# A change to a kernel

A Trainium2 kernel in raw Bass. Each change is traced through the code before it is run; then its result is given, and at the end why.

## The inputs

From the reference program:

~~~python
D_MODEL = 1024
BATCH = 1
SEQ = 1024
DEPTH = 1
GRID_W = 64
CTX_LEN = 256
HEAD_DIM = 64
ATTN_WIDTH = D_MODEL // 2
N_Q_HEADS = ATTN_WIDTH // HEAD_DIM
N_KV_HEADS = N_Q_HEADS // 4
Q_PER_KV = N_Q_HEADS // N_KV_HEADS
KV_WIDTH = N_KV_HEADS * HEAD_DIM
WINDOW = 128
BLOCK = 128
ROPE_BASE = 10000.0
RWKV_WIDTH = D_MODEL // 2
RWKV_HEAD_DIM = 64
RWKV_HEADS = RWKV_WIDTH // RWKV_HEAD_DIM
DECAY_LORA = 32
ICLR_LORA = 32
GATE_LORA = 96
RWKV_IN_WIDTH = 3 * RWKV_WIDTH + DECAY_LORA + ICLR_LORA + GATE_LORA
SHORT_CONV = 3
N_BRANCHES = 2
IN_WIDTH = ATTN_WIDTH + 2 * KV_WIDTH + RWKV_IN_WIDTH + N_BRANCHES * D_MODEL
D_FF = 4 * D_MODEL
N_MOD = 6
NORM_EPS = 1e-6
LNX_EPS = 1e-5 * RWKV_HEAD_DIM
IN_SPLITS = [ATTN_WIDTH, ATTN_WIDTH + KV_WIDTH, ATTN_WIDTH + 2 * KV_WIDTH,
             ATTN_WIDTH + 2 * KV_WIDTH + RWKV_IN_WIDTH]
DEPTH_2 = 2
SGU_HEADS = 4
SGU_HEAD_DIM = 64
SGU_W = SGU_HEADS * SGU_HEAD_DIM
CHUNK = 128
FNET_GROUPS = 4
FNET_GROUP_DIM = 64
V_DIM = 128
def setup_inputs(seed=0):
    out = dict(first_inputs(seed))
    for name, value in second_inputs(seed + 1).items():
        if name != "x":
            out[name + "_2"] = value
    return out
def setup_inputs(seed=0):
    import zlib
    import numpy as np
    out = dict(_drawn_inputs(seed))
    spreads = {}
    factors = {'ctx': 4.329,
     'norm1_g': 3.337,
     'sink': 64.0,
     'decay_w0': 3.139,
     'decay_w2': 3.361,
     'k_k': 8.0,
     'k_a': 2.74,
     'lnx_w': 8.0,
     'lnx_b': 8.0,
     'ctx_2': 7.539,
     'c_ctx_2': 3.0,
     'b_ada_2': 4.355,
     'sgu_norm_2': 8.0,
     'b_sgu_2': 8.0,
     'q_lora_norm_2': 8.0,
     'kv_lora_norm_2': 8.0,
     'q_norm_2': 8.0,
     'k_norm_2': 8.0}
    for name, (base, spread) in spreads.items():
        noise = np.random.default_rng([zlib.crc32(name.encode()), seed]).standard_normal(out[name].shape)
        drawn = base * np.exp(spread * noise) if base else spread * noise
        out[name] = jnp.asarray(drawn.astype(out[name].dtype))
    for name, factor in factors.items():
        out[name] = (out[name] * factor).astype(out[name].dtype)
    return out
~~~

## The kernel

This version passes the check below. Parts that the changes do not touch are left out, as marked.

~~~python
from contextlib import ExitStack
import numpy as np
import concourse.bass as bass
from concourse import mybir
F32 = mybir.dt.float32
I32 = mybir.dt.int32
U32 = mybir.dt.uint32
F32R = mybir.dt.float32r
ALU = mybir.AluOpType
ACT = mybir.ActivationFunctionType
AX = mybir.AxisListType
P = 128
D = 1024
KT = D // P
L = 1024
C = 256
T = L + C
# ... lines 18 to 30 left out
    def sb(self, name, shape, dt=F32):
        return self.stack.enter_context(self.nc.sbuf_tensor(f"{self.name}_{name}", shape, dt))
    def ps(self, name, shape, dt=F32):
        return self.stack.enter_context(self.nc.psum_tensor(f"{self.name}_{name}", shape, dt))
    def sem(self, name):
        self.sems.append(self.nc.alloc_semaphore(name=f"{self.name}_{name}"))
        return self.sems[-1]
    def slots(self, name, n=2):
        return [self.sem(f"{name}{b}") for b in range(n)]
# ... lines 40 to 45 left out
    def __init__(self, eng, sem, i=None, per=0):
        self.eng, self.sem, self.i, self.per, self.n = eng, sem, i, per, 0
# ... lines 48 to 74 left out
    def multiply(self, pe, b, ordinal, rhs, kt, spans, ps, rows=P):
        pe.wait_ge(self.split_done[b], ordinal + 1)
        for c, (t0, n) in enumerate(spans):
# ... lines 78 to 87 left out
            def _(act):
                for k in range(x.shape[1]):
                    nc.scalar.activation(hi[:, k], x[:, k], ACT.Copy).then_inc(hi_done, 1)
            @block.vector
            def _(dve):
                for k in range(x.shape[1]):
                    dve.wait_ge(hi_done, k + 1)
                    nc.vector.tensor_tensor(lo[:, k], x[:, k], hi[:, k].bitcast(F32), ALU.subtract)
# ... lines 96 to 101 left out
        self.mod, self.banks, self.pt, self.slots = mod, banks, pt, len(banks)
# ... lines 103 to 105 left out
        self.rows = s.sb("mod_rows", [2, 6 * D])
# ... lines 107 to 153 left out
        ps, pt = s.ps("ps", [P, 3, 512]), s.ps("pt", [P, 512])
# ... lines 155 to 157 left out
            def _(sp):
                m.load_small(sp)
                m.load(sp)
            @block.scalar
            def _(act):
                m.silu(act)
                with act.Fori(0, m.STEPS // m.slots) as i:
                    for b in range(m.slots):
                        m.read_out(act, b, i)
            @block.tensor
            def _(pe):
                pe.wait_ge(m.silu_done, 1)
                with pe.Fori(0, m.STEPS // m.slots) as i:
                    for b in range(m.slots):
                        m.multiply(pe, b, i)
                m.turn(pe)
            @block.vector
            def _(dve):
                m.add_bias(dve)
# ... lines 177 to 179 left out
        rows = s.sb("rows", [P, 2, D])
        ps = s.ps("ps", [P, 2, KT, P])
# ... lines 182 to 185 left out
            def _(sp):
                with sp.Fori(0, TURNS) as i:
                    for b in range(2):
                        sp.wait_ge(turned[b], i)
                        sp.dma_start(rows[:, b], src[bass.ds((i * 2 + b) * P, P), :]).then_inc(full[b], 16)
            @block.gpsimd
            def _(pool):
                for to, dram in beside:
                    pool.dma_start(to, dram).then_inc(others_loaded, 16)
                if beside:
                    pool.wait_ge(others_loaded, 16 * len(beside))
# ... lines 197 to 206 left out
            def _(act):
                with act.Fori(0, TURNS) as i:
                    act.wait_ge(turned[0], i + 1)
                    nc.scalar.activation(dst[:, :, bass.ds(i * 2 * P, P)], ps[:, 0], ACT.Copy).then_inc(free[0], 1)
            @block.vector
            def _(dve):
                with dve.Fori(0, TURNS) as i:
                    dve.wait_ge(turned[1], i + 1)
                    nc.vector.tensor_copy(dst[:, :, bass.ds(i * 2 * P + P, P)], ps[:, 1]).then_inc(free[1], 1)
def norm_modulate(nc, name, ones, groups, g_vec=None):
    spans = [(n, c0, min(512, gr[2] - c0)) for n, gr in enumerate(groups) for c0 in range(0, gr[2], 512)]
    with Stage(nc, name) as s:
# ... lines 219 to 226 left out
        ps = s.ps("ps", [P, len(spans), 512])
        g_loaded, squared, summed, mean_done = s.sem("g"), s.sem("squared"), s.sem("summed"), s.sem("mean")
# ... lines 229 to 232 left out
            def _(sp):
                if g_vec is not None:
                    with nc.allow_non_contiguous_dma("a vector into columns"):
                        sp.dma_start(g[:], g_vec.rearrange("(k p) -> p k", p=P)).then_inc(g_loaded, 16)
# ... lines 237 to 262 left out
            def _(pe):
                for m, (n, c0, w) in enumerate(spans):
                    for k in range(KT):
                        pe.wait_ge(squared, m * KT + k + 1)
                        nc.tensor.matmul(ps[:, m, 0:w], ones, sq[:, (m * KT + k) % 2, 0:w], start=(k == 0),
                                         stop=(k == KT - 1)).then_inc(summed, 1)
# ... lines 269 to 311 left out
            def _(sp):
                sp.dma_start(by_tiles(dram), src).then_inc(stored, 16)
                sp.wait_ge(stored, 16)
def load_matrix(nc, name, dram, dst):
    with Stage(nc, name) as s:
        loaded = s.sem("loaded")
        with nc.Block() as block:
            @block.sync
            def _(sp):
                sp.dma_start(dst[:], dram).then_inc(loaded, 16)
                sp.wait_ge(loaded, 16)
# ... lines 323 to 329 left out
        ps = s.ps("ps", [P, 3, 512])
        pr = s.ps("pr", [P, 2, 512])
        pv = s.ps("pv", [P, 2, 512])
        loaded, mul_done = s.sem("loaded"), s.slots("mul")
# ... lines 334 to 353 left out
            def _(pool):
                for m in range(NT):
                    w.split(pool, m % 2, m // 2, full=32 * (m // 2 + 1) if m < 4 else 80)
# ... lines 357 to 410 left out
        ps = s.ps("ps", [P, 2, 2, 512])
# ... lines 412 to 415 left out
            def _(sp):
                with sp.Fori(0, NT // 2) as i:
                    for b in range(2):
                        w.load(sp, b, i, by_tiles(w_gl)[:, :, bass.ds(i * (2 * P) + b * P, P)])
            @block.gpsimd
            def _(pool):
                with pool.Fori(0, NT // 2) as i:
                    for b in range(2):
                        w.split(pool, b, i)
            @block.tensor
            def _(pe):
                with pe.Fori(0, NT // 2) as i:
                    for b in range(2):
                        pe.wait_ge(ps_free[b], i)
                        w.multiply(pe, b, i, h, KT, LAT, ps[:, b])
# ... lines 431 to 447 left out
        ps = s.ps("ps", [P, 2, 3, 512])
# ... lines 449 to 469 left out
            def _(pool):
                with pool.Fori(0, 7) as i:
                    for b in range(2):
                        w.split(pool, b, i)
# ... lines 474 to 540 left out
        loaded, padded, ready = s.sem("loaded"), s.sem("padded"), s.sem("ready")
# ... lines 542 to 550 left out
            def _(sp):
                sp.dma_start(window[:], cst["window"]).then_inc(loaded, 16)
                sp.dma_start(sk[:], sink.partition_broadcast(P)).then_inc(loaded, 16)
# ... lines 554 to 674 left out
def prepare_recurrence(nc, name, cst, rkv, lora_a, lora_b, k_k, gate_g2, kk_dram, lora_in, g_dram):
    units = [(m, t0, n) for m in range(4) for t0, n in CHUNKS]
    with Stage(nc, name) as s:
# ... lines 678 to 681 left out
        ps, pg = s.ps("ps", [P, 2, 512]), s.ps("pg", [P, 2, 2, 512])
        loaded, scaled, squared, summed, clamped = (s.sem("loaded"), s.sem("scaled"), s.sem("squared"),
                                                    s.sem("summed"), s.sem("clamped"))
# ... lines 685 to 772 left out
RCH = 64
HALF_E = 0.5 * float(np.exp(-0.5))
def recurrence(nc, name, eye, masks, reset, lora_w, ka, rkv, kk, lora_in, S, y, turns, first_token, w):
# ... lines 776 to 778 left out
    PE = Order([("gb",), ("gk",), ("tb",), ("tv",), ("m0",)] + [(x, lv) for lv in range(1, LEVELS) for x in "tx"] +
               [e for c in cs for e in [("rhs", c), ("u", c)] + [("y", c)] * emit_y + [("s", c)]])
# ... lines 781 to 790 left out
    with Stage(nc, name) as s:
# ... lines 792 to 810 left out
        def tiles(bank):
            return bank.rearrange("p (s i) -> p s i", i=RCH)
        with nc.Block() as block:
# ... lines 814 to 928 left out
            def _(act):
# ... lines 930 to 947 left out
                def turn(i, final):
                    for d in dirs:
                        b = w[d]
                        act.wait_ge(pe_done[d], PE.at(i, "tb"))
                        nc.scalar.activation(b["tok"][:, 0:2], banks[d][:, 0:2].rearrange(
                            "p q (s t) -> p q s t", t=RCH), ACT.Copy).then_inc(act_done[d], 1)
                        act.wait_ge(pe_done[d], PE.at(i, "tv"))
                        nc.scalar.activation(b["tok"][:, 2], tiles(banks[d][:, 2]), ACT.Copy).then_inc(act_done[d], 1)
                    for lv in range(1, LEVELS):
                        for d in dirs:
                            act.wait_ge(pe_done[d], PE.at(i, "t", lv))
                            nc.scalar.activation(w[d]["t"], tiles(banks[d][:, 0]), ACT.Copy).then_inc(act_done[d], 1)
# ... lines 960 to 965 left out
                    for c in cs:
# ... lines 967 to 970 left out
                        for d in dirs:
                            act.wait_ge(pe_done[d], PE.at(i, "u", c))
                            nc.scalar.activation(w[d]["x"][:, 0, slots_of(d, c)], tiles(banks[d][:, 1, 0:4 * RCH]),
                                                 ACT.Copy, scale=-1.0).then_inc(act_done[d], 1)
                all_turns(act, prepare, turn)
            @block.vector
            def _(dve):
# ... lines 978 to 992 left out
                def queries(i, ahead, d):
# ... lines 994 to 996 left out
                    for q, src in enumerate((kk[:, :, t], rkv[:, 0:4, t])):
                        last = nc.vector.tensor_tensor(b["kr"][:, :, :, q], src.rearrange("p m (h i) -> p m h i", i=RCH),
                                                       b["e"][:, 1 - q].rearrange("p m (h i) -> p m h i", i=RCH),
                                                       ALU.mult)
                    last.then_inc(dve_ahead[d], 1)
# ... lines 1002 to 1006 left out
                def turn(i, final):
# ... lines 1008 to 1020 left out
                    for d in dirs:
# ... lines 1022 to 1026 left out
                        nc.vector.scalar_tensor_tensor(b["x"][:, 0], tiles(banks[d][:, 3]), -1.0, eyes,
                                                       ALU.mult, ALU.add).then_inc(dve_done[d], 1)
                    for lv in range(1, LEVELS):
                        for d in dirs:
# ... lines 1031 to 1033 left out
                            own = b["x"][:, q:2].rearrange("p q s i -> p q (s i)")
# ... lines 1035 to 1097 left out
def run_recurrences(nc, name, cst, ident, rkv, kk, kk_dram, lora_in, decay_w0, decay_w2, iclr_a0, iclr_a2, k_a, y):
    with Stage(nc, name) as s:
# ... lines 1100 to 1112 left out
        with Stage(nc, name + "_init") as s2:
# ... lines 1114 to 1117 left out
            with nc.Block() as block:
                @block.gpsimd
                def _(pool):
                    nc.gpsimd.memset(lora_w[:], 0.0).then_inc(started, 1)
                @block.sync
                def _(sp):
# ... lines 1124 to 1126 left out
                    for h in range(2):
                        sp.dma_start(eye[64 * h:64 * h + 64], cst["ident"][0:64, 0:64]).then_inc(eye_loaded, 16)
# ... lines 1129 to 1134 left out
                    for d in range(2):
                        sp.wait_ge(mask_read, d)
                        sp.dma_start(masks32, cst["masks"][:, d]).then_inc(mask_loaded[d], 16)
# ... lines 1138 to 1155 left out
def recurrence_outputs(nc, name, cst, rkv, lora_in, iclr_a0, iclr_a2, k_a, r_k, lnx_w, lnx_b, g_dram, y, yr_dram,
# ... lines 1157 to 1159 left out
    with Stage(nc, name) as s:
# ... lines 1161 to 1165 left out
        pm, pv, pb, pa = s.ps("pm", [P, 512]), s.ps("pv", [P, 512]), s.ps("pb", [P, 512]), s.ps("pa", [P, 2, 512])
        loaded, zeroed, g_loaded, vec_done = s.sem("loaded"), s.sem("zeroed"), s.slots("g_loaded"), s.sem("vec")
# ... lines 1168 to 1173 left out
        px, py = s.ps("px", [P, 2, 512]), s.ps("py", [P, 512])
# ... lines 1175 to 1177 left out
        with nc.Block() as block:
            @block.gpsimd
            def _(pool):
                nc.gpsimd.memset(lora_w[:], 0.0).then_inc(zeroed, 1)
                side.load_small(pool)
                side.load(pool)
            @block.sync
            def _(sp):
# ... lines 1186 to 1188 left out
                sp.dma_start(ones64[:], cst["ones64"]).then_inc(loaded, 16)
# ... lines 1190 to 1205 left out
            def _(pe):
                pe.wait_ge(loaded, 144)
                for q, (m, c) in enumerate(units):
# ... lines 1209 to 1216 left out
                    nc.tensor.matmul(pm[:], ones64[:], y[:, m, t], start=True, stop=True).then_inc(mean_done, 1)
# ... lines 1218 to 1246 left out
            def _(dve):
# ... lines 1248 to 1250 left out
                nc.vector.tensor_scalar(vec[:, 5], vec[:, 0], -1.0, 2.0, ALU.mult, ALU.add).then_inc(vec_done, 1)
                dve.wait_ge(vec_done, 2)
                for q, (m, c) in enumerate(units):
# ... lines 1254 to 1259 left out
                    chain(nc.vector.tensor_scalar(th[:, p, 0], th[:, p, 0], vec[:, 4, m:m + 1], vec[:, 5, m:m + 1],
                                                  ALU.mult, ALU.add))
# ... lines 1262 to 1265 left out
                    nc.vector.tensor_scalar(rs[:, p], pv[:], 1.0 / HD, LNX_EPS, ALU.mult, ALU.add
# ... lines 1267 to 1273 left out
                    chain(nc.vector.tensor_tensor(yn[:, p], yn[:, p], bon[:, p], ALU.add))
# ... lines 1275 to 1279 left out
def project(nc, name, source, tiles, kt, rhs, spans, read_out):
    with Stage(nc, name) as s:
        ps = s.ps("ps", [P, 2, len(spans), 512])
        ps_full, ps_free = s.slots("ps_full"), s.slots("ps_free")
        w = SplitWeights(nc, s, kt, ps_full, 1)
        with nc.Block() as block:
            @block.sync
            def _(sp):
                with sp.Fori(0, tiles // 2) as i:
                    for b in range(2):
                        w.load(sp, b, i, source(i * 2 + b))
            @block.gpsimd
            def _(pool):
                with pool.Fori(0, tiles // 2) as i:
                    for b in range(2):
                        w.split(pool, b, i)
            @block.tensor
            def _(pe):
                with pe.Fori(0, tiles // 2) as i:
                    for b in range(2):
                        pe.wait_ge(ps_free[b], i)
                        w.multiply(pe, b, i, rhs, kt, spans, ps[:, b])
            @block.vector
            def _(dve):
                with dve.Fori(0, tiles // 2) as i:
                    for b in range(2):
                        dve.wait_ge(ps_full[b], i + 1)
                        read_out(i * 2 + b, ps[:, b]).then_inc(ps_free[b], 1)
# ... lines 1308 to 1311 left out
def add_gated(nc, *parts):
    def read_out(m, banks):
        for x, gate, t0, n in parts:
            own = flat(x[:, bass.ds(m, 1), 0:n])
            last = nc.vector.scalar_tensor_tensor(own, flat(banks)[:, t0:t0 + n], gate[:, bass.ds(m, 1)], own,
                                                  ALU.mult, ALU.add)
        return last
    return read_out
def merge_branches(nc, name, ya, yr, w_attn, w_rwkv, gates_dram, out):
    with Stage(nc, name) as s:
# ... lines 1322 to 1324 left out
        ps = s.ps("ps", [P, 2, 2, 2, 512])
        w_full, g_full, ps_full, read, added = (s.slots("w_full"), s.slots("g_full"), s.slots("ps_full"),
                                                s.slots("read"), s.slots("added"))
        with nc.Block() as block:
# ... lines 1329 to 1352 left out
            def _(dve):
                with dve.Fori(0, KT // 2) as i:
                    for b in range(2):
                        own = flat(out[:, bass.ds(i * 2 + b, 1)])
# ... lines 1357 to 1359 left out
                        nc.vector.tensor_tensor(own, flat(ps[:, b, 0]), g[:, b, 0], ALU.mult).then_inc(read[b], 1)
# ... lines 1361 to 1363 left out
            def _(pool):
                with pool.Fori(0, KT // 2) as i:
                    for b in range(2):
                        own = flat(out[:, bass.ds(i * 2 + b, 1)])
                        pool.wait_ge(read[b], i * 2 + 2)
                        nc.gpsimd.tensor_tensor(own, own, part[:, b], ALU.add).then_inc(added[b], 1)
def mlp(nc, name, h, w_up, w_down, xT, gate):
# ... lines 1371 to 1373 left out
    with Stage(nc, name) as s:
        hid = s.sb("hid_hi", [P, KT, L], F32R), s.sb("hid_lo", [P, KT, L], F32R)
        pos, sq = s.sb("pos", [P, 2, L]), s.sb("sq", [P, L])
        ps = s.ps("ps", [P, 2, 2, 512])
# ... lines 1378 to 1380 left out
        def tiles(eng, step_up, step_down):
# ... lines 1382 to 1390 left out
        with nc.Block() as block:
            @block.sync
            def _(sp):
                tiles(sp,
                      lambda b, q, i: w.load(sp, b, up_no(q, i), by_tiles(w_up)[
                          :, :, bass.ds(q * D + i * (2 * P) + b * P, P)]),
                      lambda b, q, i: w.load(sp, b, down_no(q, i), by_tiles(w_down)[
                          :, bass.ds(q * KT, KT), bass.ds(i * (2 * P) + b * P, P)]))
            @block.gpsimd
            def _(pool):
                tiles(pool, lambda b, q, i: w.split(pool, b, up_no(q, i)),
                      lambda b, q, i: w.split(pool, b, down_no(q, i)))
            @block.tensor
            def _(pe):
# ... lines 1405 to 1412 left out
                tiles(pe, up, down)
            @block.scalar
            def _(act):
                with act.Fori(0, Q) as q:
                    with act.Fori(0, HALF) as i:
                        for b in range(2):
                            act.wait_ge(ps_free[b], up_no(q, i) + 1)
                            nc.scalar.activation(flat(hid[0][:, bass.ds(i * 2 + b, 1)]), pos[:, b], ACT.Square
                                                 ).then_inc(hi_done[b], 1)
            @block.vector
            def _(dve):
                def up(b, q, i):
# ... lines 1425 to 1431 left out
                    nc.vector.tensor_tensor(flat(hid[1][:, m]), sq[:], flat(hid[0][:, m]).bitcast(F32),
                                            ALU.subtract).then_inc(hid_done[b], 1)
# ... lines 1434 to 1437 left out
                tiles(dve, up, down)
SGU_W, FNET_W, Q_LORA, KV_LORA, ROPE_W = 256, 256, 256, 128, 64
# ... lines 1440 to 1442 left out
def project_mixers(nc, name, ones, hT, w_in, tokens, uT, vn, fT, pq, kv, kr):
    spans = [x for x in CHUNKS if x[0] < tokens]
    rows = tokens // P
    TILES = [(0, spans, uT[:, 0], ACT.Gelu_apprx_tanh), (P, spans, uT[:, 1], ACT.Gelu_apprx_tanh),
             (MIX_F, spans, fT[:, 0], ACT.Copy), (MIX_F + P, spans, fT[:, 1], ACT.Copy),
             (MIX_Q, spans, pq[:, 0], ACT.Copy), (MIX_Q + P, spans, pq[:, 1], ACT.Copy),
             (MIX_Q + Q_LORA, CHUNKS, kv, ACT.Copy), (MIX_Q + Q_LORA + KV_LORA, CHUNKS, kr, ACT.Copy)]
    with Stage(nc, name) as s:
# ... lines 1451 to 1454 left out
        ps, pv = s.ps("ps", [P, 2, 3, 512]), s.ps("pv", [P, 2, 512])
# ... lines 1456 to 1458 left out
        with nc.Block() as block:
# ... lines 1460 to 1511 left out
            def _(dve):
                dve.wait_ge(sums, rows)
                nc.vector.tensor_scalar(ss[:], ss[:], 1.0 / SGU_W, EPS, ALU.mult, ALU.add).then_inc(eps_done, 1)
# ... lines 1515 to 1519 left out
def gate_tokens(nc, name, ident, uT, vn, sgu_norm, w_sgu, b_sgu, tokens, mixT):
    rows = tokens // P
    with Stage(nc, name) as s:
        wr, wT = s.sb("wr", [P, 4, P]), s.sb("wT", [P, 4, P])
        norm, bias = s.sb("norm", [P, 2]), s.sb("bias", [P, 2, P])
        z = s.sb("z", [P, 2, 2, P])
        pT, pz = s.ps("pT", [P, 4, P]), s.ps("pz", [P, 2, 512])
        loaded, turned, copied, mixed, z_done, done = (s.sem("loaded"), s.sem("turned"), s.sem("copied"),
                                                       s.sem("mixed"), s.sem("z"), s.sem("done"))
        with nc.Block() as block:
            @block.sync
            def _(sp):
                sp.dma_start(wr[:], w_sgu.rearrange("h p q -> p h q")).then_inc(loaded, 16)
                with nc.allow_non_contiguous_dma("a vector into columns"):
                    sp.dma_start(norm[:], sgu_norm.rearrange("(k p) -> p k", p=P)).then_inc(loaded, 16)
                for h in range(4):
                    sp.dma_start(bias[h % 2 * 64:h % 2 * 64 + 64, h // 2], b_sgu[h].partition_broadcast(64)
                                 ).then_inc(loaded, 16)
            @block.tensor
            def _(pe):
                pe.wait_ge(loaded, 96)
                for h in range(4):
                    tr = nc.tensor.transpose(pT[:, h], wr[:, h], ident)
                tr.then_inc(turned, 1)
                pe.wait_ge(copied, 1)
                for t in range(rows):
                    if t >= 2:
                        pe.wait_ge(z_done, t - 1)
                    for h in range(4):
                        r = slice(h % 2 * 64, h % 2 * 64 + 64)
                        mm = nc.tensor.matmul(pz[r, t % 2, h // 2 * P:h // 2 * P + P], vn[:, t, h * 64:(h + 1) * 64],
                                              wT[:, h], start=True, stop=True)
                    mm.then_inc(mixed, 1)
            @block.scalar
            def _(act):
                act.wait_ge(turned, 1)
                nc.scalar.activation(wT[:], pT[:], ACT.Copy).then_inc(copied, 1)
            @block.vector
            def _(dve):
                dve.wait_ge(loaded, 96)
                for t in range(rows):
                    dve.wait_ge(mixed, t + 1)
                    for m in range(2):
                        last = nc.vector.scalar_tensor_tensor(z[:, t % 2, m], pz[:, t % 2, m * P:(m + 1) * P],
                                                              norm[:, m:m + 1], bias[:, m], ALU.mult, ALU.add)
                    last.then_inc(z_done, 1)
                    dve.wait_ge(z_done, t + 1)
# ... lines 1567 to 1631 stand in the diff
        g = s.sb("g", [P, tiles])
        sq, rs = s.sb("sq", [P, tiles, 512]), s.sb("rs", [P, 512])
        ps = s.ps("ps", [P, 512])
        loaded, squared, summed, eps_done, rooted, done, chain_sem = (
            s.sem("loaded"), s.sem("squared"), s.sem("summed"), s.sem("eps"), s.sem("rooted"), s.sem("done"),
            s.sem("chain"))
        with nc.Block() as block:
            @block.sync
            def _(sp):
                with nc.allow_non_contiguous_dma("a vector into columns"):
                    sp.dma_start(g[:], vec.rearrange("(k p) -> p k", p=P)).then_inc(loaded, 16)
            @block.scalar
            def _(act):
                for q, (t0, n) in enumerate(units):
                    if q:
                        act.wait_ge(summed, q)
                    nc.scalar.activation(sq[:, :, 0:n], x[:, 0:tiles, t0:t0 + n], ACT.Square).then_inc(squared, 1)
                    act.wait_ge(eps_done, q + 1)
                    nc.scalar.activation(rs[:, 0:n], rs[:, 0:n], ACT.Sqrt).then_inc(rooted, 1)
            @block.tensor
            def _(pe):
                for q, (t0, n) in enumerate(units):
                    pe.wait_ge(squared, q + 1)
                    if q:
                        pe.wait_ge(eps_done, q)
                    for k in range(tiles):
                        mm = nc.tensor.matmul(ps[:, 0:n], ones, sq[:, k, 0:n], start=(k == 0), stop=(k == tiles - 1))
                    mm.then_inc(summed, 1)
            @block.vector
            def _(dve):
                chain = Chain(dve, chain_sem)
                dve.wait_ge(loaded, 16)
                for q, (t0, n) in enumerate(units):
                    dve.wait_ge(summed, q + 1)
                    if q:
                        dve.wait_ge(done, q)
                    nc.vector.tensor_scalar(rs[:, 0:n], ps[:, 0:n], 1.0 / width, EPS, ALU.mult, ALU.add
                                            ).then_inc(eps_done, 1)
                    dve.wait_ge(rooted, q + 1)
                    chain(nc.vector.reciprocal(rs[:, 0:n], rs[:, 0:n]))
                    for k in range(tiles):
                        own = x[:, k, t0:t0 + n]
                        last = nc.vector.scalar_tensor_tensor(own, own, g[:, k:k + 1], rs[:, 0:n], ALU.mult, ALU.mult)
                    last.then_inc(done, 1)
def heads_qk(nc, name, cst, ones, latent, kt, w_nope, w_rope, shared, norm, spans, nope, rope, spare):
# ... lines 1677 to 1680 left out
    with Stage(nc, name) as s:
# ... lines 1682 to 1688 left out
        loaded, table_full = s.sem("loaded"), s.slots("table_full")
        nope_done, rope_done, squared = s.sem("nope"), s.sem("rope"), s.sem("squared")
        summed, eps_done, rooted, scaled, turned, done = (s.sem("summed"), s.sem("eps"), s.sem("rooted"),
# ... lines 1692 to 1695 left out
        with nc.Block() as block:
            @block.sync
            def _(sp):
                sp.dma_start(rot[:], cst["rot2"]).then_inc(loaded, 16)
                with nc.allow_non_contiguous_dma("vectors into columns"):
# ... lines 1701 to 1709 left out
                for u in turning[::2]:
# ... lines 1711 to 1714 left out
                    for j, (x, table) in enumerate(((cos, "cos2"), (sin, "sin2"))):
                        sp.dma_start(x[:, 0:n], cst[table][:, t0:t0 + n]).then_inc(table_full[j], 16)
            @block.tensor
            def _(pe):
# ... lines 1719 to 1738 left out
                for u, (t0, n, m) in enumerate(units):
# ... lines 1740 to 1748 left out
                    mm.then_inc(summed, 1)
# ... lines 1750 to 1754 left out
            def _(act):
                act.wait_ge(loaded, 16 * n_loads)
                def square(u):
                    t0, n, m = units[u]
                    act.wait_ge(nope_done, u + 1)
                    if u >= 2:
                        act.wait_ge(summed, u - 1)
# ... lines 1762 to 1767 left out
                    nc.scalar.activation(raw[:, u % 2, 0:n], src, ACT.Copy, scale=gr[:, 0:1]).then_inc(scaled, 1)
# ... lines 1769 to 1776 left out
            def _(dve):
                dve.wait_ge(loaded, 16 * n_loads)
                def add_eps(u):
                    _, n, _ = units[u]
                    dve.wait_ge(summed, u + 1)
# ... lines 1782 to 1784 left out
                    nc.vector.tensor_scalar(rs[:, u % 2, :, 0:n], psum[:, :, 0:n], 1.0 / QK, EPS, ALU.mult, ALU.add
# ... lines 1786 to 1805 left out
            def _(pool):
                chain = Chain(pool, chain_sem)
                for u, (t0, n, m) in enumerate(units):
                    own = raw[:, u % 2, 0:n]
                    pool.wait_ge(scaled, u + 1)
                    if u in turning:
                        pool.wait_ge(table_full[0], 16 * (u // 2 + 1))
                        pool.wait_ge(turned, u + 1)
                        chain(nc.gpsimd.tensor_tensor(own, own, cos[:, 0:n], ALU.mult))
                        pool.wait_ge(side_done, u + 1)
                        chain(nc.gpsimd.tensor_tensor(own, own, side[:, u % 2, 0:n], ALU.add))
# ... lines 1817 to 1825 left out
def values(nc, name, kv, w_ukv, v):
    with Stage(nc, name) as s:
        w = s.sb("w", [P, MH, VD])
        ps = s.ps("ps", [P, 2, 512])
        loaded, done, read = s.sem("loaded"), s.sem("done"), s.sem("read")
        with nc.Block() as block:
            @block.sync
            def _(sp):
                sp.dma_start(w[:], w_ukv.rearrange("p (h c) -> p h c", h=MH)[:, :, NOPE:]).then_inc(loaded, 16)
            @block.tensor
            def _(pe):
                pe.wait_ge(loaded, 16)
                for t in range(T // P):
                    if t >= 2:
                        pe.wait_ge(read, t - 1)
                    nc.tensor.matmul(ps[:, t % 2], kv[:, t * P:(t + 1) * P], w[:].rearrange("p h c -> p (h c)"),
                                     start=True, stop=True).then_inc(done, 1)
            @block.scalar
            def _(act):
                for t in range(T // P):
                    act.wait_ge(done, t + 1)
                    nc.scalar.activation(v[:, t], ps[:, t % 2], ACT.Copy).then_inc(read, 1)
def attend(nc, name, ident, q_nope, q_rope, k_nope, k_rope, v, q0, blocks, k0, mixT):
# ... lines 1849 to 1854 left out
    with Stage(nc, name) as s:
# ... lines 1856 to 1869 left out
        with nc.Block() as block:
            @block.gpsimd
            def _(pool):
                with pool.Fori(0, TURNS) as i:
                    for b in range(2):
                        t = bass.ds((i * 2 + b) * P + q0, P)
                        pool.wait_ge(turned_out[b], i)
                        nc.gpsimd.tensor_copy(qn[:, b], q_nope[:, :, t]).then_inc(staged[b], 1)
                        nc.gpsimd.tensor_copy(qr[:, b], q_rope[:, :, t]).then_inc(staged[b], 1)
# ... lines 1879 to 1927 left out
            def _(act):
                with act.Fori(0, TURNS) as i:
                    for u in range(U):
# ... lines 1931 to 1936 left out
                        if nt > SPLIT:
                            nc.scalar.activation(probT[:, SPLIT:nt], pT[:, SPLIT:nt], ACT.Copy).then_inc(copied_a, 1)
                        else:
                            nc.scalar.activation(nmax[:, p:p + 1], nmax[:, p:p + 1], ACT.Copy).then_inc(copied_a, 1)
# ... lines 1941 to 1982 left out
    def sb(stack, name, shape, dt=F32):
        return stack.enter_context(nc.sbuf_tensor(name, shape, dt))
# ... lines 1985 to 2016 left out
    def sb(stack, name, shape, dt=F32):
        return stack.enter_context(nc.sbuf_tensor(name, shape, dt))
# ... lines 2019 to 2037 left out
    rows = tokens // P
    with Stage(nc, name) as s:
        out = s.sb("out", [P, 2, D])
        ps = s.ps("ps", [P, 2, KT, P])
# ... lines 2042 to 2044 left out
            def _(pe):
                for t in range(rows):
                    if t >= 2:
                        pe.wait_ge(copied, t - 1)
                    for k in range(KT):
                        tr = nc.tensor.transpose(ps[:, t % 2, k], src[:, k, t * P:(t + 1) * P], ident)
                    tr.then_inc(turned, 1)
            @block.scalar
            def _(act):
                for t in range(rows):
                    act.wait_ge(turned, t + 1)
                    if t >= 2:
                        act.wait_ge(stored[t % 2], 16 * (t // 2))
                    nc.scalar.activation(out[:, t % 2], ps[:, t % 2].rearrange("p k t -> p (k t)"), ACT.Copy
                                         ).then_inc(copied, 1)
            @block.sync
            def _(sp):
                for t in range(rows):
                    sp.wait_ge(copied, t + 1)
                    sp.dma_start(dram[t * P:(t + 1) * P, :], out[:, t % 2]).then_inc(stored[t % 2], 16)
                for b in range(2):
                    sp.wait_ge(stored[b], 16 * ((rows + 1 - b) // 2))
def choose_tokens(nc, name, ident, hT, w_router, groups, idx, gain, h_dram, acc_dram, beside=None):
    rows = sum(g[1] for g in groups) // P
    N = rows * P
    CAP = max(g[2] for g in groups)
    with Stage(nc, name) as s:
# ... lines 2072 to 2080 left out
        ps = s.ps("ps", [P, 2, KT, P])
# ... lines 2082 to 2094 left out
        with nc.Block() as block:
# ... lines 2096 to 2108 left out
            def _(pool):
                nc.gpsimd.memset(zero[:], 0.0).then_inc(zero_set, 1)
                if side is not None:
                    side.load_small(pool)
                    side.load(pool)
# ... lines 2114 to 2159 left out
            def _(dve):
# ... lines 2161 to 2165 left out
                nc.vector.tensor_tensor(aff[:], pl_v, wide(top), ALU.subtract).then_inc(shifted, 1)
# ... lines 2167 to 2173 left out
                for n, (t0, tokens, cap, _) in enumerate(groups):
                    own = affT[:, t0:t0 + tokens]
# ... lines 2176 to 2180 left out
                    last = nc.vector.tensor_scalar(wheref[:, n, 0:cap], where[:, n, 0:cap], float(t0), None, ALU.add)
                    if n == len(groups) - 1:
                        last.then_inc(chosen, 1)
# ... lines 2184 to 2192 left out
def run_experts(nc, name, ident, groups, idx, gain, h_dram, acc_dram, w_gate, w_up, w_down):
# ... lines 2194 to 2200 left out
    with Stage(nc, name) as s:
# ... lines 2202 to 2209 left out
        g_full, u_full, d_full = s.slots("g_full"), s.slots("u_full"), s.slots("d_full")
        idx_ready, gathered, x_turned, x_copied = (s.slots("idx"), s.slots("gathered"), s.slots("x_turned"),
                                                   s.slots("x_copied"))
        hid_mul, silu_done, hid_done, y_mul, y_read, added = (s.slots("hid_mul"), s.slots("silu"), s.slots("hid"),
                                                              s.slots("y_mul"), s.slots("y_read"), s.slots("added"))
        passed = s.sem("passed")
        with nc.Block() as block:
            @block.sync
            def _(sp):
                with sp.Fori(0, E_N // 2) as i:
                    for b in range(2):
# ... lines 2221 to 2227 left out
                        sp.dma_start(wd[:, b], w_down[bass.ds(e, 1)].rearrange("a (k p) f -> p (a k) f", p=P)
                                     ).then_inc(d_full[b], 16)
            @block.gpsimd
            def _(pool):
# ... lines 2232 to 2243 left out
                def scatter(b, m):
                    for n, cap in enumerate(caps):
                        pool.wait_ge(y_read[b], m * U + 2 * (n + 1))
# ... lines 2247 to 2261 left out
            def _(pe):
# ... lines 2263 to 2284 left out
                def down(b, m, units):
                    pe.wait_ge(hid_done[b], m + 1)
                    pe.wait_ge(d_full[b], m * 16 + 16)
                    for u in units:
                        n, c = UNITS[u]
                        if u >= 2:
                            pe.wait_ge(y_read[b], m * U + (u - 1))
                        elif b or not isinstance(m, int):
                            pe.wait_ge(y_read[1 - b], (m + b) * U)
# ... lines 2294 to 2313 left out
            def _(act):
                with act.Fori(0, E_N // 2) as i:
                    for b in range(2):
                        for half in range(2):
                            act.wait_ge(x_turned[b], i * 2 + (half + 1))
# ... lines 2319 to 2327 left out
            def _(dve):
                with dve.Fori(0, E_N // 2) as i:
                    for b in range(2):
# ... lines 2331 to 2335 left out
                        for u, (n, c) in enumerate(UNITS):
                            dve.wait_ge(y_mul[b], i * U + (u + 1))
                            nc.vector.tensor_scalar(ys[n][:, b, c * 512:(c + 1) * 512], pY[0:caps[n], c],
                                                    gain[0:caps[n], n, bass.ds(i * 2 + b, 1)], None,
                                                    ALU.mult).then_inc(y_read[b], 1)
def add_rows(nc, name, ident, src, x, gate, tokens):
    TURNS = tokens // P // 2
    with Stage(nc, name) as s:
        rows = s.sb("rows", [P, 2, D])
        part = s.sb("part", [P, 2, KT, P])
        ps = s.ps("ps", [P, 2, KT, P])
        full, turned, read, added = s.slots("full"), s.slots("turned"), s.slots("read"), s.slots("added")
        with nc.Block() as block:
            @block.sync
            def _(sp):
                with sp.Fori(0, TURNS) as i:
                    for b in range(2):
                        sp.wait_ge(turned[b], i)
                        sp.dma_start(rows[:, b], src[bass.ds((i * 2 + b) * P, P), :]).then_inc(full[b], 16)
# ... lines 2355 to 2364 left out
            def _(dve):
                with dve.Fori(0, TURNS) as i:
                    for b in range(2):
                        dve.wait_ge(turned[b], i + 1)
                        dve.wait_ge(added[b], i)
                        nc.vector.tensor_tensor(part[:, b], ps[:, b], gate.unsqueeze(2).to_broadcast([P, KT, P]),
                                                ALU.mult).then_inc(read[b], 1)
            @block.gpsimd
            def _(pool):
                with pool.Fori(0, TURNS) as i:
                    for b in range(2):
                        pool.wait_ge(read[b], i + 1)
                        own = x[:, :, bass.ds((i * 2 + b) * P, P)]
                        nc.gpsimd.tensor_tensor(own, own, part[:, b], ALU.add).then_inc(added[b], 1)
def second_layer(nc, cst, ident, ones, a, scratch, layer, mod, next_mod, xT, cT):
    last = next_mod is None
# ... lines 2381 to 2383 left out
    def sb(stack, name, shape, dt=F32):
        return stack.enter_context(nc.sbuf_tensor(nm + name, shape, dt))
    w_in, w_uq, w_ukv = a["w_in_2"][layer], a["w_uq_2"][layer], a["w_ukv_2"][layer]
    with ExitStack() as mixing:
        mixT = sb(mixing, "mixT", [P, KT, T])
# ... lines 2389 to 2393 left out
        with ExitStack() as tmp:
            uT, fT, vn = sb(tmp, "uT", [P, 2, T]), sb(tmp, "fT", [P, 2, T]), sb(tmp, "vn", [P, T // P, SGU_W])
# ... lines 2396 to 2442 left out
        def sb(name, shape):
            return stack.enter_context(nc.sbuf_tensor(name, shape, F32))
# ... lines 2445 to 2458 left out
def constants():
# ... lines 2460 to 2463 left out
    row, col = pos // 64, pos % 64
# ... lines 2465 to 2508 left out
def kernel(**inputs):
# ... lines 2510 to 2514 left out
    arrays, a, cst = {}, {}, {}
# ... lines 2516 to 2526 left out
~~~

## The check

Each version is built for the chip and then run in the instruction-level simulator with its race detector on. The run must end, and the outputs must be finite and agree with the reference within bounds. A version can fail by a data race, a semaphore race, a deadlock, NaN or inf, wrong values, a read of memory that it has not written, or a refusal by the build. The simulator fills memory that was never written with NaN and refuses most reads of bytes that still belong to an earlier tile.

## Change 1, to the kernel above

~~~diff
--- before.py
+++ after.py
@@ -1567,65 +1567,101 @@
                     nc.vector.tensor_tensor(mixT[:, 0:2, t * P:(t + 1) * P], z[:, t % 2],
                                             uT[:, :, t * P:(t + 1) * P], ALU.mult).then_inc(done, 1)
 def fourier(nc, name, cst, fT, seqs, mixT):
-    rows = sum(n for _, n, _ in seqs) // P
-    steps = [(t0, n, sfx, t) for t0, n, sfx in seqs for t in range(n // P)]
+    HT = [(t0, n, n // 2, sfx) for t0, n, sfx in seqs]
+    tiles = [(q, t) for q, (_, _, h, _) in enumerate(HT) for t in range(h // P)]
+    NS = len(HT)
     with Stage(nc, name) as s:
         d64 = s.sb("d64", [P, 2 * P])
-        Z = s.sb("Z", [P, rows, 2, 2, P])
-        dft = s.sb("dft", [P, 2, 2, L])
-        pz, py = s.ps("pz", [P, 2, 512]), s.ps("py", [P, 4, 512])
-        loaded, d_full = s.sem("loaded"), s.slots("d_full")
-        z_done, z_read, used, y_read = s.sem("z_done"), s.sem("z_read"), s.sem("used"), s.sem("y_read")
+        even, odd = s.sb("even", [P, NS, 2, L // 2 + 1]), s.sb("odd", [P, NS, 2, L // 2])
+        Z = s.sb("Z", [P, len(tiles), 2, 2, P])
+        Zm = s.sb("Zm", [1, NS, 2, P])
+        dft = s.sb("dft", [P, len(tiles), 2, L // 2 + 1])
+        mid = s.sb("mid", [1, NS, L // 2 + 1])
+        sines = s.sb("sines", [P, NS, 2, L // 2])
+        pz, pm = s.ps("pz", [P, 2, 512]), s.ps("pm", [P, 512])
+        py, pe_mid = s.ps("py", [P, 4, 512]), s.ps("pmid", [P, 512])
+        loaded, d_full = s.sem("loaded"), s.sem("d_full")
+        folded, z_done, z_read = s.sem("folded"), s.sem("z_done"), s.sem("z_read")
+        summed, sines_read, written = s.sem("summed"), s.sem("sines_read"), s.sem("written")
         with nc.Block() as block:
             @block.sync
             def _(sp):
                 sp.dma_start(d64[:], cst["dft64"]).then_inc(loaded, 16)
-                for q, (_, n, sfx, t) in enumerate(steps):
-                    if q >= 2:
-                        sp.wait_ge(used, q - 1)
-                    for j, x in enumerate(("dft_cos_", "dft_sin_")):
-                        sp.dma_start(dft[:, q % 2, j, 0:n], cst[x + sfx][t * P:(t + 1) * P, :]
-                                     ).then_inc(d_full[q % 2], 16)
+                with nc.allow_non_contiguous_dma("a column more than half a row"):
+                    for i, (q, t) in enumerate(tiles):
+                        h, sfx = HT[q][2:]
+                        for j, x in enumerate(("dft_cos_", "dft_sin_")):
+                            sp.dma_start(dft[:, i, j, 0:h + 1], cst[x + sfx][t * P:(t + 1) * P, 0:h + 1]).then_inc(d_full, 16)
+                    for q, (_, _, h, sfx) in enumerate(HT):
+                        sp.dma_start(mid[:, q, 0:h + 1], cst["dft_cos_" + sfx][h:h + 1, 0:h + 1]).then_inc(d_full, 16)
             @block.tensor
             def _(pe):
                 pe.wait_ge(loaded, 16)
-                for t in range(rows):
-                    if t >= 2:
-                        pe.wait_ge(z_read, t - 1)
+                for i, (q, t) in enumerate(tiles):
+                    pe.wait_ge(folded, 2 * q + 2)
+                    if i >= 2:
+                        pe.wait_ge(z_read, i - 1)
                     for m in range(2):
-                        mm = nc.tensor.matmul(pz[:, t % 2, m * 2 * P:(m + 1) * 2 * P], fT[:, m, t * P:(t + 1) * P],
-                                              d64[:], start=True, stop=True)
+                        for j, x in enumerate((even, odd)):
+                            mm = nc.tensor.matmul(pz[:, i % 2, (2 * m + j) * P:(2 * m + j + 1) * P],
+                                                  x[:, q, m, t * P:(t + 1) * P], d64[:, j * P:(j + 1) * P],
+                                                  start=True, stop=True)
                     mm.then_inc(z_done, 1)
-                pe.wait_ge(z_read, rows)
-                for q, (t0, n, _, t) in enumerate(steps):
-                    pe.wait_ge(d_full[q % 2], 32 * (q // 2 + 1))
-                    if t == 0 and q:
-                        pe.wait_ge(y_read, 1)
+                for q, (_, _, h, _) in enumerate(HT):
                     for m in range(2):
-                        for c in range(0, n, 512):
-                            for j in range(2):
-                                w = min(512, n)
-                                mm = nc.tensor.matmul(py[:, m * 2 + c // 512, 0:w], Z[:, t0 // P + t, m, j],
-                                                      dft[:, q % 2, j, c:c + w], start=(t == 0 and j == 0),
-                                                      stop=(t == n // P - 1 and j == 1))
-                    mm.then_inc(used, 1)
+                        mm = nc.tensor.matmul(pm[0:1, (2 * q + m) * P:(2 * q + m + 1) * P], even[:, q, m, h:h + 1],
+                                              d64[:, 0:P], start=True, stop=True)
+                mm.then_inc(z_done, 1)
+                pe.wait_ge(z_read, len(tiles) + 1)
+                pe.wait_ge(d_full, 16 * (2 * len(tiles) + NS))
+                for q, (_, _, h, _) in enumerate(HT):
+                    own = [i for i, (own_q, _) in enumerate(tiles) if own_q == q]
+                    if q:
+                        pe.wait_ge(written, q)
+                    for m in range(2):
+                        for j in range(2):
+                            for i in own:
+                                mm = nc.tensor.matmul(py[:, 2 * m + j, 0:h], Z[:, i, m, j], dft[:, i, j, 0:h],
+                                                      start=(i == own[0]), stop=(j == 1 and i == own[-1]))
+                    for m in range(2):
+                        for i in own:
+                            nc.tensor.matmul(pe_mid[:, m:m + 1], Z[:, i, m, 0], dft[:, i, 0, h:h + 1],
+                                             start=(i == own[0]), stop=False)
+                        nc.tensor.matmul(pe_mid[:, m:m + 1], Zm[:, q, m], mid[:, q, h:h + 1], start=False, stop=True)
+                    for m in range(2):
+                        mm = nc.tensor.matmul(py[:, 2 * m, 0:h], Zm[:, q, m], mid[:, q, 0:h], start=False, stop=True)
+                    mm.then_inc(summed, 1)
+            @block.gpsimd
+            def _(pool):
+                for q, (t0, n, h, _) in enumerate(HT):
+                    nc.gpsimd.tensor_tensor(odd[:, q, :, 1:h], fT[:, :, t0 + 1:t0 + h], fT[:, :, t0 + n - 1:t0 + h:-1],
+                                            ALU.subtract)
+                    nc.gpsimd.memset(odd[:, q, :, 0:1], 0.0).then_inc(folded, 1)
             @block.scalar
             def _(act):
-                for t in range(rows):
-                    act.wait_ge(z_done, t + 1)
-                    nc.scalar.activation(Z[:, t].rearrange("p m j c -> p (m j c)"), pz[:, t % 2], ACT.Copy
+                for i in range(len(tiles)):
+                    act.wait_ge(z_done, i + 1)
+                    nc.scalar.activation(Z[:, i].rearrange("p m j c -> p (m j c)"), pz[:, i % 2], ACT.Copy
                                          ).then_inc(z_read, 1)
+                act.wait_ge(z_done, len(tiles) + 1)
+                nc.scalar.activation(Zm[:].rearrange("p q m c -> p (q m c)"), pm[0:1, 0:2 * NS * P], ACT.Copy
+                                     ).then_inc(z_read, 1)
+                for q, (_, _, h, _) in enumerate(HT):
+                    act.wait_ge(summed, q + 1)
+                    nc.scalar.activation(sines[:, q, :, 0:h], py[:, 1:4:2, 0:h], ACT.Copy).then_inc(sines_read, 1)
             @block.vector
             def _(dve):
-                q = 0
-                for t0, n, _ in seqs:
-                    q += n // P
-                    dve.wait_ge(used, q)
-                    for m in range(2):
-                        last = nc.vector.tensor_copy(
-                            mixT[:, 2 + m, t0:t0 + n],
-                            py[:, 2 * m:2 * m + 2].rearrange("p c t -> p (c t)")[:, 0:n])
-                    last.then_inc(y_read, 1)
+                for q, (t0, n, h, _) in enumerate(HT):
+                    nc.vector.tensor_copy(even[:, q, :, 0:h + 1:h], fT[:, :, t0:t0 + h + 1:h])
+                    nc.vector.tensor_tensor(even[:, q, :, 1:h], fT[:, :, t0 + 1:t0 + h], fT[:, :, t0 + n - 1:t0 + h:-1],
+                                            ALU.add).then_inc(folded, 1)
+                for q, (t0, n, h, _) in enumerate(HT):
+                    dve.wait_ge(sines_read, q + 1)
+                    to = mixT[:, 2:4, t0:t0 + n]
+                    nc.vector.tensor_copy(to[:, :, h:h + 1], pe_mid[:, 0:2].unsqueeze(2))
+                    nc.vector.tensor_tensor(to[:, :, 0:h], py[:, 0:4:2, 0:h], sines[:, q, :, 0:h], ALU.add)
+                    nc.vector.tensor_tensor(to[:, :, n - 1:h:-1], py[:, 0:4:2, 1:h], sines[:, q, :, 1:h], ALU.subtract
+                                            ).then_inc(written, 1)
 def latent_norm(nc, name, ones, x, tiles, width, vec, spans):
     units = [(t0, n) for t0, n in spans]
     with Stage(nc, name) as s:
~~~

### Trace

1. The diff, hunk by hunk.
- `steps`/`rows` give way to `HT` (t0, n, h = n//2, sfx) and `tiles` (q, t) over half the rows.
- SBUF: `even`, `odd`, smaller `Z`, new `Zm`, `mid` and `sines`, `dft` now fully resident. PSUM: `pz`, `pm`, `py`, `pe_mid`.
- Semaphores: `folded`, `summed`, `sines_read`, `written` are new. `d_full` becomes one semaphore. `used` and `y_read` go.
- Sync: every DFT half-row is loaded once, plus row h into `mid`.
- PE: products of folded tokens, a one-row product for token h, then sums for columns 0..h.
- Pool: makes `odd`, increments `folded`. ACT: copies `Z`, `Zm`, `sines`. DVE: makes `even`, increments `folded`, then writes `mixT` forwards and mirrored.

2. Sizes for the two-sequence case. `T = L + C` and the old line `if t == 0 and q: pe.wait_ge(y_read, 1)` exists only for a second sequence. Take (0, 1024) and (1024, 256): h = 512 and 128, tiles (0,0),(0,1),(0,2),(0,3),(1,0), NS = 2. PSUM is 2+1+4+1 = 8 banks, which fits exactly. SBUF grows from 37888 to 62528 bytes per partition. The tensors live around this call are partly in left-out lines, so the total cannot be formed.

3. Is the algebra right? `even[0]` = f[0], `even[h]` = f[h], and the others are f[t]+f[n-t]. `odd[0]` = 0, and the others are f[t]-f[n-t]. For n = 1024 the reversed slice `t0 + n - 1:t0 + h:-1` covers 1023..513, 511 elements, matching 1..511. The cosine part is even in output index and the sine part odd, so Y[k] = C+S and Y[n-k] = C-S. At k = h only C remains, taken from `pe_mid`. The mirrored write `to[:, :, n - 1:h:-1]` has 511 elements against `1:h`. The values agree.

4. Are the DFT waits complete? There are 5·2 + 2 = 12 DMAs, 192 increments, and the PE waits `16 * (2 * len(tiles) + NS)` = 192. Only the full total passes, so sharing the semaphore is harmless: the Trainium skill's DMA page warns about intermediate counts, and none is used here.

5. Are the accumulation groups sound? Each `py[:, 2m+j]` is a separate bank. The j = 0 banks start at own[0], stay open, and close with the `Zm` product. In `pe_mid`, column 0's group finishes before column 1's `start`, which by the PSUM page clears bits of the bank, not data. The four groups of `pm` each have one matmul. None loses a partial sum.

6. Are the new operands legal and written? `pm[0:1, ...]` comes from a 128×1 stationary operand, and `Zm`/`mid` are contractions over one row at partition 0. `Zm` reads only `pm[0:1, 0:512]`, which all four groups fill. DVE's final additions take one PSUM input and one SBUF input. Pool touches only SBUF. Steps of -1 along the free dimension are mentioned as a possible VectorE step; whether the builder's slicing produces them is not shown by a printed line.

7. PSUM reuse: `pz` at i = 2 waits `z_read` ≥ 1, and at i = 4 ≥ 3, so the same bank has been read. `pm` is read after `z_done` ≥ 6, the last PE increment. For q = 1 the PE waits `written` ≥ 1. DVE raises it after reading `py` and `pe_mid`, itself after `sines_read` ≥ 1, which ACT raises after its reads. Those chains close.

8. Does Pool's single increment per q cover both writes? The tensor_tensor has no increment and the memset follows it. Each Q7 core is FIFO and an instruction completes once all eight cores are done, so the memset's completion follows the tensor_tensor's on every core. The two write disjoint columns. Likewise DVE is a strict FIFO queue, and its increment sits on the second write of `even`.

9. What exactly does `folded` count? Pool: `nc.gpsimd.memset(odd[:, q, :, 0:1], 0.0).then_inc(folded, 1)`, once per q. DVE: `ALU.add).then_inc(folded, 1)`, once per q. The PE: `pe.wait_ge(folded, 2 * q + 2)`. With NS = 2 there are four increments: P0, P1, V0, V1. For q = 0 the wait is for 2. The intended pair is P0 and V0.

10. Can another pair satisfy the wait? Pool's loop contains no wait between q = 0 and q = 1, and neither does DVE's folding loop. P0 then P1 alone gives 2 while V0 is still outstanding. V0 then V1 alone also gives 2 while P0 is outstanding. In the second case, which the GPSIMD's slower elementwise rate makes plausible, the PE goes on to read `odd[:, 0, m, 0:128]` against Pool's unfinished write. Nothing else orders the PE after Pool's q = 0: no other wait of the PE involves Pool before that matmul.

11. Does something gate the second trip after all? DVE's first wait is `sines_read` in its later loop, and Pool has none at all. V1 and P1 can therefore come before the PE consumes the wait for 2. Only the q = 1 wait for 4 is unambiguous, being the full total. With one sequence (NS = 1) the wait for 2 is also the full total, so only the two-sequence call exposes the fault. The exact call is in left-out lines, but the removed code's handling of a later `q` and the `rows`/`t0 // P` indexing point to two sequences for the layer that keeps its context.

12. Weighing. The loads, banks, arithmetic and downstream handshakes close. The remaining fault is `folded`: one counter raised by two unordered engines, waited on at an intermediate value which different increments can meet. It is at the first PE wait of the stage, ahead of any wrong read. A detector examining semaphore orderings should report this ambiguity even if the timing gives V0 and P0 first. The resulting memory race on `odd` or `even` is secondary, and a refusal of the reversed slices is less likely. The forecast is a semaphore race.

Verdict before the run: it fails with a semaphore race (chance of passing: 10 in 100).

### Result

The version failed with a semaphore race.

~~~text
SemaphoreRace: PE (I-12055) waits for semaphore $102 l0_fnet_folded >= 2, which can be met by Pool (I-12130) (incremented it to 1), DVE (I-12154) (incremented it to 2) and also by DVE (I-12154) (incremented it to 2), DVE (I-12156) (incremented it to 4): on hardware the wait may pass after either.
~~~

## Trying a fix

Steps 9 to 11 found this. Pool I-12130 and DVE I-12154 are P0 and V0; DVE I-12156 is V1, so V0 and V1 can meet PE I-12055's count of 2. Waiting for the full total, `2 * NS`, leaves no alternative and needs no new semaphore.

~~~diff
--- before.py
+++ after.py
@@ -1599,5 +1599,5 @@
                 pe.wait_ge(loaded, 16)
                 for i, (q, t) in enumerate(tiles):
-                    pe.wait_ge(folded, 2 * q + 2)
+                    pe.wait_ge(folded, 2 * NS)
                     if i >= 2:
                         pe.wait_ge(z_read, i - 1)
~~~

Pool and DVE each raise `folded` NS times, so `2 * NS` is reached only after every increment. Neither folding loop waits for anything, so the stronger wait cannot deadlock. The PE only gives up starting the first sequence before the second is folded. The remaining risk is a fault hidden behind this one, such as an error in the mirrored values; the traced handshakes make that less likely. Chance of passing: 88 in 100.

The patched version passed the check.

The run confirms that with all folding increments counted no ambiguity remains, and that the rest of the change passes the check; the patched version was not run on a chip. The patch cures the fault with more order than needed: products for the first sequence now wait for the second to be folded, an overlap that one semaphore per engine would keep. No other counter printed in `fourier` is raised by two engines.

## Why change 1 failed

The rule comes from the message: different sets of increments must not be able to meet one wait. Before the change the PE multiplied `fT` directly, with no folding by two engines to wait for, and `z_done`, `z_read`, `used` and `y_read` were each raised by a single engine.

The result on a chip can be wrong. The Trainium skill's overview of the architecture says engines run in parallel and synchronize only through semaphores, so the PE could multiply `odd` before Pool wrote it. How often that would happen was not measured.

The trace in hindsight. Steps 9 and 10 decided it: a wait at 2 of 4 increments, with step 10's second case as the alternative that the message reports.

Step 12 has one false phrase: "It is at the first PE wait of the stage". The first is `pe.wait_ge(loaded, 16)`; the `folded` wait is the second.

Steps 2 and 11 inferred two sequences, since the call is left out; the count of 4 in the message shows at least two, and the 512 columns of `pm` hold the products of no more than two. The patched version was built and passed, so the reversed slices left open in step 6 are accepted and the SBUF tensors whose total step 2 left open fit.

To carry over. When a change lets increments that nothing orders, such as those of two engines, share one semaphore, list for each wait the increments that it does not count. Each is safe if it is ordered after the wait, or after all the increments that the wait counts. If one is ordered after neither, add such an order, wait for the full total, or give each engine its own semaphore.
